# A change to a kernel

A Trainium2 kernel in raw Bass. Each change is traced through the code before it is run; then its result is given, and at the end why.

## The inputs

From the reference program:

~~~python
D_MODEL = 1024
BATCH = 1
SEQ = 256
DEPTH = 2
N_MIXERS = 2
MIX_WIDTH = 2 * D_MODEL
EPS = 1e-6
MEM_LEN = 256
MEM_HEADS = 4
MEM_WIDTH = MIX_WIDTH // 4
MEM_HEAD_DIM = MEM_WIDTH // MEM_HEADS
SSD_HEAD_DIM = 64
SSD_INNER = MIX_WIDTH - MEM_WIDTH
SSD_HEADS = SSD_INNER // SSD_HEAD_DIM
SSD_GROUPS = 4
SSD_HEADS_PER_GROUP = SSD_HEADS // SSD_GROUPS
SSD_STATE = 128
SSD_CONV = 4
SSD_CHUNK = 128
SSD_CONV_DIM = SSD_INNER + 2 * SSD_GROUPS * SSD_STATE
SSD_IN = SSD_INNER + SSD_CONV_DIM + SSD_HEADS + MEM_WIDTH
SB_HEAD_DIM = 128
SB_WIDTH = MIX_WIDTH - MEM_WIDTH
SB_HEADS = SB_WIDTH // SB_HEAD_DIM
SB_BLOCK = 128
SB_IN = 3 * SB_WIDTH + MEM_WIDTH
FFN_HIDDEN = ((-(-8 * D_MODEL // 3) + 255) // 256) * 256
N_SSD_LAYERS = (DEPTH + 1) // 2
N_SB_LAYERS = DEPTH // 2
kernel_name = "hybrid_ssd_stickbreak_memxattn_trunk"
~~~

The reference program's inputs, by name, type and shape:

~~~text
x: float32 [1, 256, 1024]
mem: float32 [1, 256, 1024]
mix_norm_g: float32 [2, 1024]
ffn_norm_g: float32 [2, 1024]
mem_norm_g: float32 [1024]
mem_w_kv: float32 [2, 1024, 1024]
mem_q_norm_g: float32 [2, 128]
mem_k_norm_g: float32 [2, 128]
ssd_w_in: float32 [1, 1024, 4632]
ssd_conv_w: float32 [1, 4, 2560]
ssd_conv_b: float32 [1, 2560]
ssd_dt_bias: float32 [1, 24]
ssd_a_log: float32 [1, 24]
ssd_d: float32 [1, 24]
ssd_norm_g: float32 [1, 1536]
ssd_w_out: float32 [1, 2048, 1024]
sb_w_in: float32 [1, 1024, 5120]
sb_q_norm_g: float32 [1, 128]
sb_k_norm_g: float32 [1, 128]
sb_w_out: float32 [1, 2048, 1024]
ffn_w_gate_up: float32 [2, 1024, 5632]
ffn_w_down: float32 [2, 2816, 1024]
~~~

## The kernel

This version passes the check below. Parts that the changes do not touch are left out, as marked.

~~~python
from contextlib import ExitStack
import concourse.bass as bass
from concourse import mybir
P = 128
SEQ, D, MEM = 256, 1024, 256
TOK = SEQ // P
KT = D // P
MIX = 2 * D
MEM_W = MIX // 4
MEM_HEADS = 4
INNER = MIX - MEM_W
GROUPS, STATE, HP = 4, 128, 64
HEADS = INNER // HP
HPG = HEADS // GROUPS
GW = INNER // GROUPS
CONV = 4
CONV_DIM = INNER + 2 * GROUPS * STATE
SB_HEADS = INNER // P
FFN = ((-(-8 * D // 3) + 255) // 256) * 256
EPS = 1e-6
FT = CONV_DIM // P
MT = MIX // P
HT = FFN // P
SCALE = float(P) ** -0.5
RING = 4
COLS = 512
UNIT_KT = 4
QM0 = INNER + CONV_DIM
DTQ = (HEADS + MEM_W) // 2
XB = INNER
# ... lines 31 to 37 left out
FFN_BLOCKS = FFN // 256
OUT0_ROWS = [12, 0, 14, 2, 4, 6, 8, 10]
OUT1_ROWS = [12, 14, 0, 2, 4, 6, 8, 10]
DOWN_ROWS = list(range(0, HT, 2))
# ... lines 42 to 49 left out
UNITS = U_DOWN1 + len(DOWN_ROWS)
U_SEG = 17
# ... lines 52 to 59 left out
GC = [(g, c) for g in range(GROUPS) for c in range(TOK)]
HEAD_NORMS = ["qm0", "km0", "km1", "qm1", "k0", "k1", "k2", "q0", "q1", "q2"]
PLAN = {u: [] for u in range(-1, UNITS)}
def _plan():
    def at(u, *steps):
        PLAN[u] += steps
    def block_end(name):
        names = [n for n, _, _ in IN0]
        if name in names:
            return U_IN0 + 2 * names.index(name) + 1
        return U_IN1 + 2 * [n for n, _, _ in IN1].index(name) + 1
    def input_transposes(u, p):
        at(u, *[("xT", p, t, h) for t in range(TOK) for h in range(2)])
    at(-1, ("par", 0))
    input_transposes(-1, 0)
    at(1, ("par", 1))
    at(4, ("dt",))
    at(6, ("cs",))
    at(7, ("hT", "qm0", 0), ("hT", "qm0", 1), ("memnorm",))
    at(8, ("csT",))
    for i, u in enumerate((2, 8, 10, 12, 14)):
        for h in range(2):
            at(u + h, ("xb", i, h))
            if i >= 3:
                continue
            at((u if i else 6) + h + 1, ("silu", i, h))
        if i == 0:
            at(7, ("memT", 0, 0), ("memT", 0, 1))
        elif i == 1:
            at(9, ("memT", 1, 0), ("memT", 1, 1))
        elif i == 2:
            at(11, ("Bn",))
        elif i == 3:
            at(12, ("G", 0), ("G", 1))
        if i >= 3:
            at(u + 1, ("xsn", i - 3, 0), ("xsn", i - 3, 1), ("silu", i, 0))
            if i == 3:
                at(u + 2, ("silu", i, 1))
    at(16, ("silu", 4, 1))
    at(17, ("xsn", 2, 0), ("xsn", 2, 1))
    at(17, ("hT", "km0", 0), ("hT", "km0", 1))
    for i in range(len(GC) + 2):
        if 1 <= i <= len(GC):
            at(U_SEG + i, ("seg", *GC[i - 1]), ("segm", *GC[i - 1]))
        if i >= 2:
            g, c = GC[i - 2]
            at(U_SEG + i, ("yd", g, c))
            at(U_SEG + i, ("yo", g) if c else ("st", g))
    def memory_attention(l, u_scores, u_p, u_o):
        for u, (hp, t) in zip(u_scores, [(0, 0), (0, 1), (1, 0), (1, 1)]):
            at(u, ("sc", l, hp, t))
            at(u + 1, ("pn", l, hp, t))
        for hp in range(2):
            at(u_p[2 * hp], ("pT", l, 2 * hp))
            at(u_p[2 * hp + 1], ("pT", l, 2 * hp + 1))
            at(u_o[hp], ("mo", l, hp))
        for steps in PLAN.values():
            if ("mo", l, 0) in steps and ("pT", l, 2) in steps:
                assert steps.index(("mo", l, 0)) < steps.index(("pT", l, 2))
# ... lines 119 to 123 left out
    at(31, *[("yT", j) for j in range(3, 6)])
    input_transposes(U_FFN0 - 1, 1)
    for l, u in ((0, U_FFN0), (1, U_FFN1)):
        for j in range(FFN_BLOCKS):
            at(u + 2 * j + 2, ("ffnT", l, j))
    input_transposes(U_IN1 - 1, 2)
    u = block_end("v0") + 1
    pairs = SB_HEADS // 2
    for i in range(pairs + 1):
        if i < pairs:
            at(u + 2 * i, ("z", 2 * i), ("z", 2 * i + 1))
            at(u + 2 * i + 1, ("zd", 2 * i), ("zd", 2 * i + 1))
        if i > 0:
            b = 2 * i - 1
            at(u + 2 * i, ("sps", b), ("C", b - 1), ("C", b))
            at(u + 2 * i + 1, ("O", b - 1), ("O", b))
    for n in ("qm1", "k0", "k1", "k2", "q0", "q1", "q2"):
        at(block_end(n) + 2, ("hT", n, 0), ("hT", n, 1))
    k = block_end("qm1") + 4
    memory_attention(1, (k, k + 2, k + 2, k + 4), (k + 5, k + 5, k + 8, k + 8), (k + 6, k + 12))
    for n in HEAD_NORMS:
        at(block_end("dtq1" if n == "qm0" else n) + 1, ("hn", n))
    input_transposes(U_FFN1 - 1, 3)
_plan()
NO_BANK = ("gate", "silu", "seg", "segm", "pn", "dt", "memnorm", "sps", "zd", "hn")
EARLY, MIDDLE = ("seg", "pn", "zd", "sps", "hn"), ("segm",)
USES = {s: i for i, s in enumerate(s for u in sorted(PLAN) for s in PLAN[u] if s[0] not in NO_BANK)}
NAT = {"B": ("xb", 0, 1), "qm0": ("hT", "qm0", 1), "C": ("xb", 1, 1), "xs0": ("xb", 2, 1),
       "xs1": ("xb", 3, 1), "xs2": ("xb", 4, 1), "km0": ("hT", "km0", 1), "km1": ("hT", "km1", 1)}
NAT.update({n: ("hT", n, 1) for n in ("qm1", "k0", "k1", "k2", "q0", "q1", "q2")})
NAT_ORDER = list(NAT)
assert HEAD_NORMS == [n for n in NAT_ORDER if n[0] in "kq"]
CONV_TILES = [12, 16, 0, 4, 8]
def trunk(nc, x, mem, mix_norm_g, ffn_norm_g, mem_norm_g, mem_w_kv, mem_q_norm_g, mem_k_norm_g,
          ssd_w_in, ssd_conv_w, ssd_conv_b, ssd_dt_bias, ssd_a_log, ssd_d, ssd_norm_g, ssd_w_out,
          sb_w_in, sb_q_norm_g, sb_k_norm_g, sb_w_out, ffn_w_gate_up, ffn_w_down, out):
    F, R, I32 = mybir.dt.float32, mybir.dt.float32r, mybir.dt.int32
    ACT, ALU, AX = mybir.ActivationFunctionType, mybir.AluOpType, mybir.AxisListType
    ctx = ExitStack()
    with ctx:
        def sb(name, shape, dt=F):
            return ctx.enter_context(nc.sbuf_tensor(name, shape, dt))
        def under(specs):
            guards = [nc.sbuf_tensor(*s) for s in specs]
            made = [g.__enter__() for g in guards]
            for g in reversed(guards):
                g.__exit__(None, None, None)
            return made
        UW = UNIT_KT * COLS
# ... lines 173 to 176 left out
        aT_lo = sb("aT_lo", [P, KT, SEQ], R)
        xr = sb("xr", [P, TOK, D])
        nat = [sb(f"nat{i}", [P, TOK, COLS]) for i in range(2)]
        sq = sb("sq", [P, D])
        hg2 = sb("hg", [P, 2, 4, P])
        hg = [hg2[:, i] for i in range(2)]
# ... lines 183 to 188 left out
        ROWS_A, ROWS_B = 80 + 20 + 8, 16 + 12 + 6
# ... lines 190 to 195 left out
        def cols(n):
            taken[0] += n
            return small[:, taken[0] - n:taken[0]]
# ... lines 199 to 214 left out
        bcT, xsT, bn, gm, xpad, xdte, seg = under(
            [("bcT", [P, 8, SEQ], F), ("xsT", [P, 4, SEQ], F), ("bn", [P, 4, P], F),
             ("gm", [P, GROUPS, 2, P], F), ("xpad", [P, 2, HPG, P], F), ("xdte", [P, GW], F),
             ("seg", [P, 2, HPG, P], F)])
# ... lines 219 to 225 left out
        mT_lo = sb("mT_lo", [P, KT, SEQ], R)
# ... lines 227 to 236 left out
        def qmT(l, h):
            return qmT0[:, h:h + 2, :] if l == 0 else hg[h // 2].rearrange("p (a b) t -> p a (b t)", a=2)
        acc = [[ctx.enter_context(nc.psum_tensor(f"acc{i}{j}", [P, COLS], F)) for j in range(2)]
               for i in range(2)]
        bank = [ctx.enter_context(nc.psum_tensor(f"bank{i}", [P, COLS], F)) for i in range(4)]
        cs_rows = nc.dram_tensor("cs_rows", (TOK * GROUPS, HPG * P), F, kind="Internal").ap()
        sems = {}
        def S(name):
            if name not in sems:
                sems[name] = ctx.enter_context(nc.semaphore(name))
            return sems[name]
        raw_landed = [S(f"raw_landed{i}") for i in range(RING)]
        hi_ready, lo_ready, unit_used = S("hi_ready"), S("lo_ready"), S("unit_used")
        acc_done = S("acc_done")
        acc_free = [S(f"acc_free{i}") for i in range(2)]
        bank_full = [S(f"bank_full{i}") for i in range(4)]
        bank_read = [S(f"bank_read{i}") for i in range(4)]
        def col_unit(w, c0, width, half):
            rows = w[half * UNIT_KT * P:(half + 1) * UNIT_KT * P, c0:c0 + width]
            return rows.rearrange("(t p) n -> p t n", p=P)
        def gate_up_unit(l, j, half):
            return [col_unit(ffn_w_gate_up[l], g * FFN + j * 256, 256, half) for g in range(2)]
        def row_unit(w, kt):
            return w[kt * P:(kt + 2) * P, :].rearrange("(t p) n -> p t n", p=P)
        SRC = []
        for name, c0, width in IN0:
# ... lines 263 to 271 left out
        LANDED = []
        for u, (src, _) in enumerate(SRC):
            LANDED.append((LANDED[u - RING] if u >= RING else 0) + 16 * (2 if isinstance(src, list) else 1))
        PIECES = [2 if u < 2 else 1 for u in range(UNITS)]
        def split_count(u, piece):
            return sum(PIECES[:u]) + piece + 1
        def piece_cols(u, piece):
            n = SRC[u][1] // PIECES[u]
            return slice(piece * n, (piece + 1) * n)
        def wait_landed(eng, u, piece):
            if piece == 0:
                eng.wait_ge(raw_landed[u % RING], LANDED[u])
            else:
                eng.wait_ge(S(f"raw_rest{u}"), 16)
        ENDS = {}
        for i, (name, _, width) in enumerate(IN0):
            ENDS[U_IN0 + 2 * i + 1] = ("block", A_IN0 + i, name, width)
        for i, (name, _, width) in enumerate(IN1):
# ... lines 290 to 300 left out
        def wait_acc(eng, u, j, rows_j=None):
            kind, a = ENDS[u][:2]
            if j == (3 if kind == "rows" else 1):
                eng.wait_ge(unit_used, u + 1)
            else:
                eng.wait_ge(acc_done, done_before[a] + j + 1)
        ROWS_AT = [A_OUT0, A_DOWN0, A_OUT1, A_DOWN1]
        MODE = {}
# ... lines 309 to 317 left out
        def wait_acc_read(eng, a, j):
            eng.wait_ge(acc_free[a % 2], col_free[a] - TOK + j + 1)
        def T(step):
            return bank[USES[step] % 4]
        def wait_full(eng, step):
            eng.wait_ge(bank_full[USES[step] % 4], USES[step] // 4 + 1)
        def wait_read(eng, step):
            eng.wait_ge(bank_read[USES[step] % 4], USES[step] // 4 + 1)
        def filled(step, ins):
            ins.then_inc(bank_full[USES[step] % 4], 1)
        def read(step, ins):
            ins.then_inc(bank_read[USES[step] % 4], 1)
        BLOCK_ACC = {n: A_IN0 + i for i, (n, _, _) in enumerate(IN0)}
        BLOCK_ACC.update({n: A_IN1 + i for i, (n, _, _) in enumerate(IN1)})
        def natb(name):
            return nat[NAT_ORDER.index(name) % 2]
        def each(ap, n):
            return ap.unsqueeze(2).broadcast_to([P, ap.shape[1], n])
        def whole(ap, k):
            return ap.unsqueeze(1).broadcast_to([P, k, ap.shape[1]])
        def heads_of(c, g, n=HPG, first=0):
            at = c * HEADS + g * HPG + first
            return slice(at, at + n)
        def conv_w(j, ft):
            return vcol[:, j * FT + ft:j * FT + ft + 1]
        def conv_b(ft):
            return vcol[:, 80 + ft:81 + ft]
        MIX_G = ROWS_A + ROWS_B
        XT_GAIN = [MIX_G, ROWS_A, MIX_G + KT, ROWS_A + KT, 100]
        NORM_G = ROWS_A + 16
        MQ, MK, SQ_, SK_ = ROWS_A + 28, ROWS_A + 30, ROWS_A + 32, ROWS_A + 33
        def xt_index(step):
            if step[0] == "memT":
                return 4 + 2 * step[1] + step[2]
            _, p, t, h = step
            return (0 if p == 0 else 4 + 4 * p) + 2 * t + h
        def weights(h):
            c = slice(0, SEQ) if h % 2 == 0 else slice(SEQ, SEQ + P)
            return lsb[:, h // 2 % 2 * 2:h // 2 % 2 * 2 + 2, c]
        SC_ORDER = [(l, hp, t) for l in range(2) for hp in range(2) for t in range(TOK)]
        block = ctx.enter_context(nc.Block())
        @block.sync
        def _(sp):
            def x_in(t):
                for h in range(2):
                    c = slice(h * COLS, (h + 1) * COLS)
                    sp.dma_start(xr[:, t, c], x[0, t * P:(t + 1) * P, c]).then_inc(S(f"x_landed{t}{h}"), 16)
            def cs_out():
                wait_read(sp, ("csT",))
                sp.dma_start(cs_rows.rearrange("k (h t) -> (k h) t", h=HPG),
                             vrow[0:TOK * HEADS, 2, :]).then_inc(S("cs_rows_written"), 16)
            def decays_in(i):
                g, c = GC[i]
                sp.wait_ge(S("cs_rows_written"), 16)
                if i >= 3:
                    wait_full(sp, ("yd", *GC[i - 3]))
                k = c * GROUPS + g
                sp.dma_start(segs[i % 3].rearrange("p h t -> p (h t)"),
                             cs_rows[k:k + 1, :].broadcast_to([P, HPG * P])).then_inc(S(f"decays_landed{i % 3}"), 16)
            def piece_in(u, piece):
                src, n = SRC[u]
                dst = raw[u][:, 0:n].rearrange("p (t n) -> p t n", t=UNIT_KT)
                kk = slice(piece * 2, piece * 2 + 2)
                sem = S(f"raw_rest{u}") if piece else raw_landed[u]
                sp.dma_start(dst[:, kk, :], src[:, kk, :]).then_inc(sem, 16)
            x_in(0)
            piece_in(0, 0)
            x_in(1)
            piece_in(0, 1)
            piece_in(1, 0)
            piece_in(1, 1)
            for u in range(2, UNITS):
                if u == RING + 3:
                    for t in range(TOK):
                        sp.dma_start(memn[:, t, :], mem[0, t * P:(t + 1) * P, :]).then_inc(S("mem_landed"), 16)
                src, n = SRC[u]
                if u >= RING:
                    sp.wait_ge(unit_used, u - RING + 1)
                srcs = src if isinstance(src, list) else [src]
                dst = raw[u % RING][:, 0:n].rearrange("p (t g n) -> p t g n", t=srcs[0].shape[1], g=len(srcs))
                for g, part in enumerate(srcs):
                    sp.dma_start(dst[:, :, g, :], part).then_inc(raw_landed[u % RING], 16)
                if u == 8 + RING:
                    cs_out()
                if U_SEG - 1 <= u - RING < U_SEG - 1 + len(GC):
                    decays_in(u - RING - U_SEG + 1)
# ... lines 404 to 451 left out
            def diag_mask(v):
                return nc.gpsimd.tensor_tensor(v, v, whole(tlt[:], 2), ALU.mult)
# ... lines 454 to 472 left out
        def _(act):
            made = [0]
            def link(ins):
                made[0] += 1
                ins.then_inc(S("act_seq"), 1)
                act.wait_ge(S("act_seq"), made[0])
            def f(out_, in_, func=ACT.Copy, **k):
                return nc.scalar.activation(out_, in_, func, **k)
            act.dma_start(vrow[0:16, 2, :], mix_norm_g.rearrange("l (f p) -> (l f) p", p=P)).then_inc(S("gain_landed"), 16)
            act.preload_act_table_set("natural_log_exp_and_others")
            split_at = [0]
            def split_piece(v, piece):
                c = piece_cols(v, piece)
                wait_landed(act, v, piece)
                f(hi[v % RING][:, c], raw[v % RING][:, c]).then_inc(hi_ready, 1)
            def split_to(u):
                while split_at[0] < min(u, UNITS):
                    for piece in range(PIECES[split_at[0]]):
                        split_piece(split_at[0], piece)
                    split_at[0] += 1
            def first_inputs():
                split_piece(0, 0)
                for h in range(2):
                    step_xT(("xT", 0, 0, h))
                split_piece(0, 1)
                for h in range(2):
                    step_xT(("xT", 0, 1, h))
                split_at[0] = 1
                split_to(3)
            ssq_sums = [0]
            def sum_squares(p, src):
                i = ssq_sums[0]
                for t in range(TOK):
                    f(sq[:], src[:, t, :], ACT.Square, accum_out=ssq_x[:, t:t + 1]).then_inc(S("x_ssq"), 1)
                    act.wait_ge(S("x_ssq"), TOK * i + t + 1)
                ssq_sums[0] += 1
            def end_block(u, a, name, width):
                rs = rstd_x[4 if name[1:2] == "m" and name[0] in "kv" else (0 if u < U_OUT0 else 2)]
                if name == "B":
                    act.wait_ge(S("rstd"), 1)
                if name == "km0":
                    act.wait_ge(S("rstd"), 2)
                if name == "qm1":
                    act.wait_ge(S("rstd"), 4)
                if name in NAT_ORDER and NAT_ORDER.index(name) >= 2:
                    wait_full(act, NAT[NAT_ORDER[NAT_ORDER.index(name) - 2]])
                for t in range(TOK):
                    wait_acc(act, u, t)
                    ps, r = acc[a % 2][t], rs[:, t:t + 1]
                    if name == "dtq0":
                        link(f(dtv[:, t * HEADS:(t + 1) * HEADS], ps[:, 0:HEADS], scale=r))
                        last = f(natb("qm0")[:, t, 0:width - HEADS], ps[:, HEADS:width], scale=r)
                    elif name == "dtq1":
                        last = f(natb("qm0")[:, t, DTQ - HEADS:MEM_W], ps[:, 0:width], scale=r)
# ... lines 527 to 538 left out
                if name in HEAD_NORMS:
# ... lines 540 to 542 left out
                    if i:
                        act.wait_ge(S("nat_normed"), i)
                    f(sq[:], natb(name)[:].rearrange("p t n -> p (t n)"), ACT.Square).then_inc(S("squares"), 1)
            def dt_scan():
                act.wait_ge(S("dt_biased"), 1)
                link(f(dta, dtv, ACT.Abs))
                link(f(dta, dta, ACT.Exp, scale=-1.0))
                f(dta, dta, ACT.Ln, bias=1.0).then_inc(S("dt_log"), 1)
                act.wait_ge(S("head_vectors_landed"), 48)
                f(alog_b, alog_b, ACT.Exp).then_inc(S("dt_log"), 1)
            def step_xT(step):
                i = xt_index(step)
                mem_ = step[0] == "memT"
                t, h = step[-2:]
                dst = (mT_hi if mem_ else aT_hi)[:, 4 * h:4 * h + 4, t * P:(t + 1) * P]
                act.wait_ge(S("hg"), i + 1)
                f(dst, hg[i % 2]).then_inc(S("aT_hi"), 1)
            def conv_first(i, h):
                step, n = ("xb", i, h), 2 * i + h
                ft = CONV_TILES[i] + 2 * h
                wait_full(act, step)
                if n == 0:
                    wait_read(act, ("par", 1))
                if n >= 2:
                    act.wait_ge(S("conv_silu"), n - 1)
                for q in range(2):
                    last = f(conv[n % 2][:, q, :], T(step)[:, q * SEQ:(q + 1) * SEQ], ACT.Identity,
                             scale=conv_w(3, ft + q), bias=conv_b(ft + q))
                last.then_inc(S("conv_first"), 1)
            def conv_silu(i, h):
                wait_read(act, ("xb", i, h))
                if i >= 3 and h == 0:
                    wait_full(act, ("xsn", i - 3, 1))
                dst = bcT[:, 4 * i + 2 * h:4 * i + 2 * h + 2, :] if i < 2 else xsT[:, 2 * h:2 * h + 2, :]
                f(dst, conv[h][:], ACT.Silu).then_inc(S("conv_silu"), 1)
            def steps(step):
                kind = step[0]
                if kind in ("xT", "memT"):
                    step_xT(step)
                elif kind == "dt":
                    dt_scan()
                elif kind == "memnorm":
                    act.wait_ge(S("mem_landed"), 32)
                    sum_squares(4, memn)
                elif kind == "cs":
                    wait_read(act, step)
                    f(dte, dte, ACT.Exp).then_inc(S("cs_exp"), 1)
                    f(ecs, cs[:, HEADS:2 * HEADS], ACT.Exp).then_inc(S("cs_exp"), 1)
                elif kind == "hT":
                    _, name, h = step
                    if name[:2] == "qm":
                        l = int(name[2])
                        dst, gain = qmT(l, 2 * h), vcol[:, MQ + l:MQ + l + 1]
                    elif name[:2] == "km":
                        l = int(name[2])
                        dst, gain = kmT[l][:, 2 * h:2 * h + 2, :], vcol[:, MK + l:MK + l + 1]
# ... lines 599 to 602 left out
                    wait_full(act, step)
                    read(step, f(dst.rearrange("p h t -> p (h t)"), T(step)[:], scale=gain))
                elif kind == "xb":
                    conv_first(step[1], step[2])
                elif kind == "silu":
                    conv_silu(step[1], step[2])
                elif kind == "xsn":
# ... lines 610 to 626 left out
                elif kind == "gate":
                    half = step[1]
                    if half == 0:
                        wait_acc_read(act, BLOCK_ACC["z0"], 1)
                        for t in range(TOK):
                            f(zs[:, t, 0:COLS], zs[:, t, 0:COLS], ACT.Silu).then_inc(S("z_silu"), 1)
                    for g in (2 * half, 2 * half + 1):
                        act.wait_ge(S("gated"), g + 1)
# ... lines 635 to 701 left out
            for u in range(-1, UNITS):
                if u == -1 or u in ENDS and ENDS[u][0] == "rows":
# ... lines 704 to 714 left out
                    if u == -1:
                        for t in range(TOK):
                            for h in range(2):
                                act.wait_ge(S(f"x_landed{t}{h}"), 16)
                        sum_squares(0, xr)
                    else:
# ... lines 721 to 748 left out
            for t in range(TOK):
                for h in range(2):
                    act.wait_ge(S("x_added"), 13 + 2 * t + h)
                    c = slice(h * COLS, (h + 1) * COLS)
                    act.dma_start(out[0, t * P:(t + 1) * P, c], xr[:, t, c]).then_inc(S("out_written"), 16)
            act.wait_ge(S("out_written"), 64)
        @block.vector
        def _(dve):
            made = [0]
            def link(ins):
                made[0] += 1
                ins.then_inc(S("dve_seq"), 1)
                dve.wait_ge(S("dve_seq"), made[0])
            v = nc.vector
            split_at = [0]
            def split_piece(w, piece):
                c = piece_cols(w, piece)
                dve.wait_ge(hi_ready, split_count(w, piece))
                v.tensor_tensor(lo[w % RING][:, c], raw[w % RING][:, c],
                                hi[w % RING][:, c].bitcast(F), ALU.subtract).then_inc(lo_ready, 1)
            def split_to(u):
                while split_at[0] < min(u, UNITS):
                    for piece in range(PIECES[split_at[0]]):
                        split_piece(split_at[0], piece)
                    split_at[0] += 1
            def rsqrt(dst, ssq, n, count, done, nth):
                a, h, t = v8[:, 0:n], h8[:, 0:n], t8[:, 0:n]
# ... lines 776 to 782 left out
                    last = v.scalar_tensor_tensor(dst, t, 1.5, dst, ALU.add, ALU.mult)
                    if i < 2:
                        link(last)
                last.then_inc(done, 1)
                dve.wait_ge(done, nth)
            def row_norm(p, i):
                dve.wait_ge(S("x_ssq"), TOK * i)
                rsqrt(rstd_x[p], ssq_x, 2, D, S("rstd"), i)
            def input_gain(step):
                h = step[-1]
                g0 = XT_GAIN[4 if step[0] == "memT" else step[1]] + 4 * h
                wait_full(dve, step)
                v.tensor_tensor(hg[h], T(step)[:].rearrange("p (k t) -> p k t", k=4),
                                each(vcol[:, g0:g0 + 4], P), ALU.mult).then_inc(S("hg"), 1)
            def input_lo(step):
                mem_, (t, h) = step[0] == "memT", step[-2:]
                sl = (slice(None), slice(4 * h, 4 * h + 4), slice(t * P, (t + 1) * P))
                dve.wait_ge(S("aT_hi"), xt_index(step) + 1)
                read(step, v.tensor_tensor((mT_lo if mem_ else aT_lo)[sl], hg[h],
                                           (mT_hi if mem_ else aT_hi)[sl].bitcast(F), ALU.subtract))
            def input_tile(first):
                halves = [first[:-1] + (h,) for h in range(2)]
                for step in halves:
                    input_gain(step)
                for step in halves:
                    input_lo(step)
            def first_inputs():
                input_gain(("xT", 0, 0, 0))
                input_gain(("xT", 0, 0, 1))
                split_piece(0, 0)
                input_lo(("xT", 0, 0, 0))
                wait_read(dve, ("xT", 0, 0, 0))
                input_gain(("xT", 0, 1, 0))
                split_piece(0, 1)
                input_lo(("xT", 0, 1, 0))
                input_lo(("xT", 0, 0, 1))
                wait_read(dve, ("xT", 0, 0, 1))
                input_gain(("xT", 0, 1, 1))
                input_lo(("xT", 0, 1, 1))
                split_at[0] = 1
                split_to(3)
            def steps(step):
                kind = step[0]
                if kind == "par" and step[1] == 0:
                    wait_full(dve, step)
                    read(step, v.tensor_copy(vcol[:, MIX_G:MIX_G + 16], T(step)[:, 0:16]))
                    wait_read(dve, step)
                elif kind == "par":
                    wait_full(dve, step)
                    link(v.tensor_copy(vcol[:, 0:ROWS_A], T(step)[:, 0:ROWS_A]))
                    read(step, v.tensor_copy(vcol[:, ROWS_A:ROWS_A + ROWS_B], T(step)[:, P:P + ROWS_B]))
                    wait_read(dve, step)
                    link(v.tensor_scalar(gq_scaled, vcol[:, SQ_:SQ_ + 1], SCALE, None, ALU.mult))
                elif kind == "memT" and step[2] == 0:
                    input_tile(step)
                elif kind == "memnorm":
                    row_norm(4, 2)
                elif kind == "dt":
                    dve.wait_ge(S("head_vectors_landed"), 48)
                    for t in range(TOK):
# ... lines 843 to 845 left out
                    dve.wait_ge(S("dt_log"), 2)
                    link(v.scalar_tensor_tensor(dt, dtv, 0.0, dta, ALU.max, ALU.add))
                    v.scalar_tensor_tensor(da.rearrange("p (t h) -> p t h", t=TOK),
                                           dt.rearrange("p (t h) -> p t h", t=TOK), -1.0,
                                           whole(alog_b, TOK), ALU.mult, ALU.mult).then_inc(S("da"), 1)
                elif kind == "cs":
# ... lines 852 to 854 left out
                    dve.wait_ge(S("cs_exp"), 2)
                    v.tensor_tensor(dte, dte, dt[:, 0:HEADS], ALU.mult).then_inc(S("dtdte"), 1)
                elif kind == "xb":
                    _, i, h = step
# ... lines 859 to 909 left out
                elif kind == "gate":
                    half = step[1]
                    if half == 0:
                        dve.wait_ge(S("z_silu"), TOK)
                    wait_acc_read(dve, BLOCK_ACC[("z1", "z2")[half]], 1)
                    dve.wait_ge(S("y_whole"), 2 * half + 2)
                    for g in (2 * half, 2 * half + 1):
                        s = slice(g * GW, (g + 1) * GW)
                        v.tensor_tensor(y[:, :, s], y[:, :, s], zs[:, :, s], ALU.mult).then_inc(S("gated"), 1)
                    dve.wait_ge(S("y_ssq"), TOK * 2 * (half + 1))
                    ryh = ry[:, 4 * half:4 * half + 4]
                    rsqrt(ryh, ssqy[:, 4 * half:4 * half + 4], 4, GW, S("y_rstd"), half + 1)
# ... lines 922 to 994 left out
            def head_norm(name):
                i = HEAD_NORMS.index(name)
                dve.wait_ge(S("squares"), i + 1)
                link(v.reduce_sum(ssq8, sq[:].rearrange("p (h n) -> p h n", n=P), axis=AX.X))
                rsqrt(r8, ssq8, 8, P, S("head_rstd"), i + 1)
                b = natb(name)[:].rearrange("p t (h n) -> p (t h) n", n=P)
                v.tensor_tensor(b, b, each(r8, P), ALU.mult).then_inc(S("nat_normed"), 1)
            for u in range(-1, UNITS):
                if u == -1:
                    steps(("par", 0))
# ... lines 1005 to 1018 left out
                            input_tile(("xT", i, t, 0))
# ... lines 1020 to 1043 left out
                for step in PLAN[u]:
                    if step[0] not in EARLY + MIDDLE:
                        steps(step)
        @block.tensor
        def _(pe):
            mm = nc.tensor.matmul
            def begin(step):
                i = USES[step]
                if i >= 4:
                    pe.wait_ge(bank_read[i % 4], i // 4)
                return bank[i % 4]
            def tr(dst, src):
                return nc.tensor.transpose(dst, src, ident[:])
            def products(ps, stat_hi, stat_lo, mov_hi, mov_lo, first, last):
                mm(ps, stat_hi, mov_lo, start=first, stop=False)
                mm(ps, stat_hi, mov_hi, start=False, stop=False)
                return mm(ps, stat_lo, mov_hi, start=False, stop=last)
            def wait_acc_free(a, j):
                b = a - 2
                if b < 0:
                    return
                if b in MODE:
                    _, i, t = MODE[b]
                    pe.wait_ge(S("x_added"), 4 * i + 2 * t + j + 1)
                else:
                    wait_acc_read(pe, b, j)
            def col_products(u, a, half, t, width, act_hi, act_lo):
                s = u % RING
                if half == 0:
                    wait_acc_free(a, t)
                per = UNIT_KT // PIECES[u]
                for k in range(UNIT_KT):
                    if k % per == 0:
                        pe.wait_ge(lo_ready, split_count(u, k // per))
                    kt = half * UNIT_KT + k
                    tt, w = slice(t * P, (t + 1) * P), slice(k * width, (k + 1) * width)
                    last = products(acc[a % 2][t][:, 0:width], act_hi[:, kt, tt], act_lo[:, kt, tt],
                                    hi[s][:, w], lo[s][:, w], kt == 0, kt == KT - 1)
                return last
            def row_products(u, a, kt0, t, first, final, act_hi, act_lo):
                s = u % RING
                pe.wait_ge(lo_ready, split_count(u, 0))
                for h in range(2):
                    if first:
                        wait_acc_free(a + t, h)
                    for k in range(2):
                        tt, w = slice(t * P, (t + 1) * P), slice(k * D + h * COLS, k * D + (h + 1) * COLS)
                        last = products(acc[(a + t) % 2][h][:], act_hi[:, kt0 + k, tt], act_lo[:, kt0 + k, tt],
                                        hi[s][:, w], lo[s][:, w], first and k == 0, final and k == 1)
                    if final and (t, h) != (1, 1):
                        last.then_inc(acc_done, 1)
                return last
            def steps(step):
                kind = step[0]
                if kind in NO_BANK:
                    return
                b = begin(step)
# ... lines 1101 to 1109 left out
                elif kind == "xT":
                    _, p, t, h = step
                    if p == 0:
                        pe.wait_ge(S(f"x_landed{t}{h}"), 16)
                    else:
                        pe.wait_ge(S("x_added"), 4 * (p - 1) + 2 * t + h + 1)
# ... lines 1116 to 1129 left out
                elif kind == "hT":
                    _, name, h = step
                    pe.wait_ge(S("nat_normed"), HEAD_NORMS.index(name) + 1)
                    for q in range(2):
                        for t in range(TOK):
# ... lines 1135 to 1186 left out
                elif kind == "sc":
                    _, l, hp, t = step
                    for h in range(2):
                        wait_read(pe, ("hT", f"km{l}", h))
                        wait_read(pe, ("hT", f"qm{l}", h))
                    for h in range(2):
                        hh = 2 * hp + h
# ... lines 1194 to 1218 left out
                elif kind == "z":
                    h = step[1]
                    for n in ("k", "q"):
                        wait_read(pe, ("hT", f"{n}{h // 4}", h % 4 // 2))
                    mm(b[:, 0:SEQ], kT[:, h, 0:P], qT[:, h, :], start=True, stop=True)
                    last = mm(b[:, SEQ:SEQ + P], kT[:, h, P:SEQ], qT[:, h, P:SEQ], start=True, stop=True)
                elif kind == "C":
# ... lines 1226 to 1229 left out
                    n = SEQ if h % 2 == 0 else P
                    c = slice(0, SEQ) if h % 2 == 0 else slice(SEQ, SEQ + P)
                    sums_ = b[:, 0:2 * n].rearrange("p (h t) -> p h t", t=n)
                    for i, part in enumerate(sp_parts):
                        last = mm(sums_, tgt_r[:], part[:, :, c], start=(i == 0), stop=(h % 2 == 1 and i == 1))
                    if h % 2 == 0:
                        for i, part in enumerate(sp_parts):
# ... lines 1237 to 1240 left out
                    pe.wait_ge(S("w_masked"), h // 2 * 2 + 2)
                    if h % 4 == 0:
                        wait_acc_read_all(BLOCK_ACC[f"v{h // 4}"])
                    mm(b[:, 0:SEQ], vn[:, 0, h * P:(h + 1) * P], w[:, 0:SEQ], start=True, stop=False)
                    last = mm(b[:, P:SEQ], vn[:, 1, h * P:(h + 1) * P], w[:, SEQ:SEQ + P], start=False, stop=True)
                filled(step, last)
            def wait_acc_read_all(a):
                for t in range(TOK):
                    wait_acc_read(pe, a, t)
            def inputs_ready(p, t):
                for h in range(2):
                    wait_read(pe, ("memT", t, h) if p == 4 else ("xT", p, t, h))
            def column_phase(u0, a0, p, widths, memory=()):
                for i, width in enumerate(widths):
                    u, a = u0 + 2 * i, a0 + i
                    operand = (mT_hi, mT_lo) if i in memory else (aT_hi, aT_lo)
                    if p == i == 0:
                        for half in range(2):
                            for t in range(TOK):
                                wait_read(pe, ("xT", 0, t, half))
                                last = col_products(u + half, a, half, t, width, *operand)
                                if half == 1 and t == 0:
                                    last.then_inc(acc_done, 1)
                            last.then_inc(unit_used, 1)
                            for step in PLAN[u + half]:
                                steps(step)
                        continue
                    if i == 0:
                        inputs_ready(p, 0)
                        col_products(u, a, 0, 0, width, *operand)
                        for h in range(2):
                            steps(("xT", p, 1, h))
                        col_products(u + 1, a, 1, 0, width, *operand).then_inc(acc_done, 1)
                        inputs_ready(p, 1)
                        col_products(u, a, 0, 1, width, *operand).then_inc(unit_used, 1)
                        for step in PLAN[u]:
                            steps(step)
                        col_products(u + 1, a, 1, 1, width, *operand).then_inc(unit_used, 1)
                        for step in PLAN[u + 1]:
                            steps(step)
                        continue
                    if memory and i == min(memory):
                        for t in range(TOK):
                            inputs_ready(4, t)
                    for half in range(2):
                        last = col_products(u + half, a, half, 0, width, *operand)
                        if half == 1:
                            last.then_inc(acc_done, 1)
                        col_products(u + half, a, half, 1, width, *operand).then_inc(unit_used, 1)
                        for step in PLAN[u + half]:
                            steps(step)
            def row_phase(u0, a0, p, rows, needs, act_hi, act_lo):
                def part(i, t):
                    return row_products(u0 + i, a0, rows[i], t, i == 0, i == len(rows) - 1, act_hi, act_lo)
                n = len(rows)
                for i in range(n - 2):
                    for step in needs(rows[i]):
                        wait_read(pe, step)
                    part(i, 0)
                    part(i, 1).then_inc(unit_used, 1)
                    for step in PLAN[u0 + i]:
                        steps(step)
                for i in (n - 2, n - 1):
                    for step in needs(rows[i]):
                        wait_read(pe, step)
                    part(i, 0)
                part(n - 2, 1).then_inc(unit_used, 1)
                for h in range(2 if p else 0):
                    steps(("xT", p, 0, h))
                part(n - 1, 1).then_inc(unit_used, 1)
            def keep_warm(n):
                for _ in range(n):
                    mm(acc[1][0][:, 0:P], ones[:], ones[:], start=True, stop=True)
            pe.wait_ge(S("ones_made"), 1)
            keep_warm(7)
            for step in PLAN[-1]:
                steps(step)
                if step == ("xT", 0, 0, 1):
                    keep_warm(4)
            keep_warm(2)
            column_phase(U_IN0, A_IN0, 0, [b[2] for b in IN0], [i for i, b in enumerate(IN0) if b[0][1:2] == "m"])
            row_phase(U_OUT0, A_OUT0, 1, OUT0_ROWS,
                      lambda kt: [("mo", 0, (kt - 12) // 2)] if kt >= 12 else [("yT", kt // 2)], oT_hi0, oT_lo0)
            column_phase(U_FFN0, A_FFN0, 1, [COLS] * FFN_BLOCKS)
            row_phase(U_DOWN0, A_DOWN0, 2, DOWN_ROWS, lambda kt: [("ffnT", 0, kt // 2)], uT_hi, uT_lo)
            column_phase(U_IN1, A_IN1, 2, [b[2] for b in IN1])
            row_phase(U_OUT1, A_OUT1, 3, OUT1_ROWS,
                      lambda kt: [("mo", 1, (kt - 12) // 2)] if kt >= 12 else [("O", kt), ("O", kt + 1)],
                      oT_hi1, oT_lo1)
            column_phase(U_FFN1, A_FFN1, 3, [COLS] * FFN_BLOCKS)
            row_phase(U_DOWN1, A_DOWN1, None, DOWN_ROWS, lambda kt: [("ffnT", 1, kt // 2)], uT_hi, uT_lo)
_INS = ["x", "mem", "mix_norm_g", "ffn_norm_g", "mem_norm_g", "mem_w_kv", "mem_q_norm_g", "mem_k_norm_g",
        "ssd_w_in", "ssd_conv_w", "ssd_conv_b", "ssd_dt_bias", "ssd_a_log", "ssd_d", "ssd_norm_g", "ssd_w_out",
        "sb_w_in", "sb_q_norm_g", "sb_k_norm_g", "sb_w_out", "ffn_w_gate_up", "ffn_w_down"]
def kernel(**inputs):
# ... lines 1336 to 1340 left out
    for name in _INS:
        a = np.ascontiguousarray(inputs[name])
        arrays[f"in_{name}"] = a
        args.append(nc.dram_tensor(f"in_{name}", a.shape, mybir.dt.from_np(a.dtype), kind="ExternalInput").ap())
    out = nc.dram_tensor("out", (1, SEQ, D), mybir.dt.float32, kind="ExternalOutput").ap()
# ... lines 1346 to 1348 left out
~~~

## The check

Each version is built for the chip and then run in the instruction-level simulator with its race detector on. The run must end, and the outputs must be finite and agree with the reference within bounds. A version can fail by a data race, a semaphore race, a deadlock, NaN or inf, wrong values, a read of memory that it has not written, or a refusal by the build. The simulator fills memory that was never written with NaN and refuses most reads of bytes that still belong to an earlier tile.

## Change 1, to the kernel above

~~~diff
--- before.py
+++ after.py
@@ -71,15 +71,17 @@
     def input_transposes(u, p):
         at(u, *[("xT", p, t, h) for t in range(TOK) for h in range(2)])
     at(-1, ("par", 0))
-    input_transposes(-1, 0)
+    at(-1, *[("xT", 0, t, h) for h in range(2) for t in range(TOK)])
     at(1, ("par", 1))
     at(4, ("dt",))
     at(6, ("cs",))
-    at(7, ("hT", "qm0", 0), ("hT", "qm0", 1), ("memnorm",))
+    at(7, ("hT", "qm0", 0), ("hT", "qm0", 1))
+    at(8, ("memsq",))
+    at(12, ("memnorm",))
     at(8, ("csT",))
     for i, u in enumerate((2, 8, 10, 12, 14)):
         for h in range(2):
-            at(u + h, ("xb", i, h))
+            at(u + (h if i else 3 * h), ("xb", i, h))
             if i >= 3:
                 continue
             at((u if i else 6) + h + 1, ("silu", i, h))
@@ -145,7 +147,7 @@
         at(block_end("dtq1" if n == "qm0" else n) + 1, ("hn", n))
     input_transposes(U_FFN1 - 1, 3)
 _plan()
-NO_BANK = ("gate", "silu", "seg", "segm", "pn", "dt", "memnorm", "sps", "zd", "hn")
+NO_BANK = ("gate", "silu", "seg", "segm", "pn", "dt", "memsq", "memnorm", "sps", "zd", "hn")
 EARLY, MIDDLE = ("seg", "pn", "zd", "sps", "hn"), ("segm",)
 USES = {s: i for i, s in enumerate(s for u in sorted(PLAN) for s in PLAN[u] if s[0] not in NO_BANK)}
 NAT = {"B": ("xb", 0, 1), "qm0": ("hT", "qm0", 1), "C": ("xb", 1, 1), "xs0": ("xb", 2, 1),
@@ -350,7 +352,7 @@
             if step[0] == "memT":
                 return 4 + 2 * step[1] + step[2]
             _, p, t, h = step
-            return (0 if p == 0 else 4 + 4 * p) + 2 * t + h
+            return 2 * h + t if p == 0 else 4 + 4 * p + 2 * t + h
         def weights(h):
             c = slice(0, SEQ) if h % 2 == 0 else slice(SEQ, SEQ + P)
             return lsb[:, h // 2 % 2 * 2:h // 2 % 2 * 2 + 2, c]
@@ -358,10 +360,9 @@
         block = ctx.enter_context(nc.Block())
         @block.sync
         def _(sp):
-            def x_in(t):
-                for h in range(2):
-                    c = slice(h * COLS, (h + 1) * COLS)
-                    sp.dma_start(xr[:, t, c], x[0, t * P:(t + 1) * P, c]).then_inc(S(f"x_landed{t}{h}"), 16)
+            def x_in(t, h):
+                c = slice(h * COLS, (h + 1) * COLS)
+                sp.dma_start(xr[:, t, c], x[0, t * P:(t + 1) * P, c]).then_inc(S(f"x_landed{t}{h}"), 16)
             def cs_out():
                 wait_read(sp, ("csT",))
                 sp.dma_start(cs_rows.rearrange("k (h t) -> (k h) t", h=HPG),
@@ -380,12 +381,10 @@
                 kk = slice(piece * 2, piece * 2 + 2)
                 sem = S(f"raw_rest{u}") if piece else raw_landed[u]
                 sp.dma_start(dst[:, kk, :], src[:, kk, :]).then_inc(sem, 16)
-            x_in(0)
-            piece_in(0, 0)
-            x_in(1)
-            piece_in(0, 1)
-            piece_in(1, 0)
-            piece_in(1, 1)
+            for half in range(2):
+                for t in range(TOK):
+                    x_in(t, half)
+                    piece_in(half, t)
             for u in range(2, UNITS):
                 if u == RING + 3:
                     for t in range(TOK):
@@ -492,13 +491,15 @@
                     split_at[0] += 1
             def first_inputs():
                 split_piece(0, 0)
-                for h in range(2):
-                    step_xT(("xT", 0, 0, h))
+                step_xT(("xT", 0, 0, 0))
                 split_piece(0, 1)
-                for h in range(2):
-                    step_xT(("xT", 0, 1, h))
-                split_at[0] = 1
-                split_to(3)
+                split_piece(1, 0)
+                step_xT(("xT", 0, 1, 0))
+                step_xT(("xT", 0, 0, 1))
+                split_piece(1, 1)
+                step_xT(("xT", 0, 1, 1))
+                split_at[0] = 2
+                split_to(4)
             ssq_sums = [0]
             def sum_squares(p, src):
                 i = ssq_sums[0]
@@ -581,8 +582,9 @@
                     step_xT(step)
                 elif kind == "dt":
                     dt_scan()
-                elif kind == "memnorm":
+                elif kind == "memsq":
                     act.wait_ge(S("mem_landed"), 32)
+                    act.wait_ge(S("nat_normed"), 1)
                     sum_squares(4, memn)
                 elif kind == "cs":
                     wait_read(act, step)
@@ -808,19 +810,21 @@
                     input_lo(step)
             def first_inputs():
                 input_gain(("xT", 0, 0, 0))
-                input_gain(("xT", 0, 0, 1))
                 split_piece(0, 0)
                 input_lo(("xT", 0, 0, 0))
+                split_piece(0, 1)
+                input_gain(("xT", 0, 1, 0))
                 wait_read(dve, ("xT", 0, 0, 0))
-                input_gain(("xT", 0, 1, 0))
-                split_piece(0, 1)
+                input_gain(("xT", 0, 0, 1))
                 input_lo(("xT", 0, 1, 0))
+                wait_read(dve, ("xT", 0, 1, 0))
+                input_gain(("xT", 0, 1, 1))
+                split_piece(1, 0)
                 input_lo(("xT", 0, 0, 1))
-                wait_read(dve, ("xT", 0, 0, 1))
-                input_gain(("xT", 0, 1, 1))
+                split_piece(1, 1)
                 input_lo(("xT", 0, 1, 1))
-                split_at[0] = 1
-                split_to(3)
+                split_at[0] = 2
+                split_to(4)
             def steps(step):
                 kind = step[0]
                 if kind == "par" and step[1] == 0:
@@ -1067,12 +1071,12 @@
                     pe.wait_ge(S("x_added"), 4 * i + 2 * t + j + 1)
                 else:
                     wait_acc_read(pe, b, j)
-            def col_products(u, a, half, t, width, act_hi, act_lo):
+            def col_products(u, a, half, t, width, act_hi, act_lo, ks=range(UNIT_KT)):
                 s = u % RING
-                if half == 0:
+                if half == 0 and ks[0] == 0:
                     wait_acc_free(a, t)
                 per = UNIT_KT // PIECES[u]
-                for k in range(UNIT_KT):
+                for k in ks:
                     if k % per == 0:
                         pe.wait_ge(lo_ready, split_count(u, k // per))
                     kt = half * UNIT_KT + k
@@ -1250,20 +1254,28 @@
             def inputs_ready(p, t):
                 for h in range(2):
                     wait_read(pe, ("memT", t, h) if p == 4 else ("xT", p, t, h))
+            def first_block(u, a, width, act_hi, act_lo):
+                wait_read(pe, ("xT", 0, 0, 0))
+                col_products(u, a, 0, 0, width, act_hi, act_lo, (0, 1))
+                steps(("xT", 0, 0, 1))
+                col_products(u, a, 0, 0, width, act_hi, act_lo, (2, 3))
+                steps(("xT", 0, 1, 1))
+                wait_read(pe, ("xT", 0, 1, 0))
+                col_products(u, a, 0, 1, width, act_hi, act_lo).then_inc(unit_used, 1)
+                for step in PLAN[u]:
+                    steps(step)
+                wait_read(pe, ("xT", 0, 0, 1))
+                col_products(u + 1, a, 1, 0, width, act_hi, act_lo).then_inc(acc_done, 1)
+                wait_read(pe, ("xT", 0, 1, 1))
+                col_products(u + 1, a, 1, 1, width, act_hi, act_lo).then_inc(unit_used, 1)
+                for step in PLAN[u + 1]:
+                    steps(step)
             def column_phase(u0, a0, p, widths, memory=()):
                 for i, width in enumerate(widths):
                     u, a = u0 + 2 * i, a0 + i
                     operand = (mT_hi, mT_lo) if i in memory else (aT_hi, aT_lo)
                     if p == i == 0:
-                        for half in range(2):
-                            for t in range(TOK):
-                                wait_read(pe, ("xT", 0, t, half))
-                                last = col_products(u + half, a, half, t, width, *operand)
-                                if half == 1 and t == 0:
-                                    last.then_inc(acc_done, 1)
-                            last.then_inc(unit_used, 1)
-                            for step in PLAN[u + half]:
-                                steps(step)
+                        first_block(u, a, width, *operand)
                         continue
                     if i == 0:
                         inputs_ready(p, 0)
@@ -1313,11 +1325,11 @@
                     mm(acc[1][0][:, 0:P], ones[:], ones[:], start=True, stop=True)
             pe.wait_ge(S("ones_made"), 1)
             keep_warm(7)
-            for step in PLAN[-1]:
-                steps(step)
-                if step == ("xT", 0, 0, 1):
-                    keep_warm(4)
-            keep_warm(2)
+            steps(("par", 0))
+            steps(("xT", 0, 0, 0))
+            keep_warm(6)
+            steps(("xT", 0, 1, 0))
+            keep_warm(4)
             column_phase(U_IN0, A_IN0, 0, [b[2] for b in IN0], [i for i, b in enumerate(IN0) if b[0][1:2] == "m"])
             row_phase(U_OUT0, A_OUT0, 1, OUT0_ROWS,
                       lambda kt: [("mo", 0, (kt - 12) // 2)] if kt >= 12 else [("yT", kt // 2)], oT_hi0, oT_lo0)
~~~

### Trace

1. The hunks in order.
- `_plan`: the first four `xT` steps go to half-major order, `memsq` is split off at unit 8, `memnorm` moves to 12, and `("xb", 0, 1)` moves from unit 3 to 5.
- `NO_BANK`: gains `memsq`.
- `xt_index`: p = 0 becomes `2 * h + t`; this index drives semaphores `hg` and `aT_hi`, and the choice of buffer `hg[i % 2]`.
- Sync: `x_in(t, h)` interleaved with `piece_in(half, t)`.
- ACT: `first_inputs` reordered, `memsq` gains a wait on `nat_normed`.
- DVE: `first_inputs` reordered.
- PE: `col_products` gets `ks`, `first_block` is new, and the warm-up on `acc[1][0]` is rearranged.

2. Bank numbering. PLAN[-1] now gives par = 0, (0,0,0) = 1, (0,1,0) = 2, (0,0,1) = 3, (0,1,1) = 4, in tuple form (p,t,h). The banks are 0, 1, 2, 3, 0. PE issues par, 000, 010, 001, 011, which is the same order. `begin(("xT",0,1,1))` waits for `bank_read[0] >= 1`, met by the read of par. USES and issue order agree.

3. DMA. The order is x00, unit 0 piece 0, x10, unit 0 piece 1, x01, unit 1 piece 0, x11, unit 1 piece 1 (x written as t,h). Each x quarter has its own semaphore, and the second piece of each unit has `raw_rest{u}`. Destinations are disjoint. Nothing here shares a count.

4. Counting the splits. PIECES is 2, 2, 1, ..., so `split_count` gives 1, 2 for unit 0 and 3, 4 for unit 1. ACT emits (0,0), (0,1), (1,0), (1,1), then `split_to(4)` from 2: units 2 and 3. DVE does the same order. Ring slots 0 to 3 are used once each, so no reuse arises.

5. The new index against the buffers. For p = 0: 000 → 0, 010 → 1, 001 → 2, 011 → 3. ACT has `act.wait_ge(S("hg"), i + 1)` and `f(dst, hg[i % 2])`. DVE, in `input_gain`, has `v.tensor_tensor(hg[h], ...)` with `h = step[-1]`, and `input_lo` subtracts from `hg[h]`. Do both engines choose the same buffer? Formerly i = 2t + h, hence i % 2 = h. Now i % 2 = t for p = 0:
- 000: DVE writes hg[0], ACT reads hg[0].
- 010: DVE writes hg[0], ACT reads hg[1].
- 001: DVE writes hg[1], ACT reads hg[0].
- 011: DVE writes hg[1], ACT reads hg[1].
Neither `input_gain` nor `input_lo` is touched by the diff, and both are printed in full. The middle two steps mismatch.

6. Following the mismatch in time. DVE runs: gain 000 (hg[0], count 1), split 0/0, lo 000 (waits `aT_hi >= 1`), split 0/1, gain 010 (hg[0], count 2), wait_read 000, gain 001 (hg[1], count 3), lo 010 (waits `aT_hi >= 2`). ACT runs: split 0/0, cast 000, split 0/1, split 1/0, then cast 010: waits `hg >= 2` and reads hg[1]. Gain 001 writes the same hg[1]. Is anything between them? ACT waits only for count 2, and gain 001 posts count 3, so the write need not precede the read. In the other direction DVE's last wait before gain 001 is `wait_read` of 000 and `wait_full` of 001. PE's transpose of 001 follows k = 0, 1 of unit 0, which depends on `lo_ready` 1 and the read of 000, not on `aT_hi` 2. So the read need not precede the write either. The two accesses to hg[1] are unordered: a data race on SBUF.

7. Could hg[1] be read unwritten first? On printed lines nothing writes hg[1] before gain 001. ACT's cast 010 comes after split 1/0, which needs the unit 1 piece 0 DMA, queued behind x01. By sizes, x01 is 256 KiB and that piece 512 KiB, so gain 001 often lands before ACT arrives; on a slower PE path ACT reads unwritten bytes. That depends on timing, while the missing order holds always.

8. The remaining steps in this routine. Cast 001 (i = 2) waits `hg >= 3` and reads hg[0], which holds the gain of 010. Then DVE's gain 011 writes hg[1] before `input_lo(("xT",0,0,1))` reads hg[1], so lo 001 uses the data of 011. Even without the race, aT_hi for tile 1 half 0 and tile 0 half 1 would hold another step's values. The low parts would be their residues against hg, so hi plus lo is roughly what hg held at the lo step: 010 may be repaired to float32r rounding, but 001 sums to the product of 011. Wrong values would follow as well.

9. Does the DVE wait pattern order gain 010 against lo 000? Both use hg[0], lo 000 reading and gain 010 writing, with only split 0/1 between, its `hi_ready` wait and the `wait_full` of 010. The removed placement had `wait_read(dve, ("xT", 0, 0, 0))` before gain 010; it now stands after. VectorE is a strict FIFO by the Trainium skill's PSUM page, but that page's statement is not a completion fence, so this is a second possible complaint of the same class.

10. Deadlock. Gain 001 needs the PE transpose after `lo_ready` 1. Lo 010 needs cast 010, which needs splits 0/1 and 1/0 on ACT, both DMA-fed. Gain 011 waits for bank 0's second fill; PE reaches it after k = 2, 3 with `lo_ready` 2. Lo 001 needs `aT_hi` 3, cast after `hg` 3. Cast 011 needs `hg` 4. No cycle.

11. `first_block`. Tile 0 half 0 starts accumulation at kt = 0 and continues with k = 2, 3; the transposes between use banks 3 and 0, not acc. `acc_done` is incremented once and `unit_used` twice, as before. Warm-up writes acc[1][0] only, on PE itself.

12. `memsq`. The new wait `nat_normed >= 1` is posted by head_norm of qm0, whose transposes already sit at unit 7. `row_norm(4, 2)` waits for `x_ssq` 4, and km0 needs `rstd` 2. Part of the unit loop is left out, so the exact unit order there is not judged. The moved `("xb", 0, 1)` keeps conv order 0, 1, and silu (0,1) stays at unit 8, after it.

13. Weighing. The hg mismatch is met in the first microseconds on every schedule. The unordered pair is gain 001's write and cast 010's read of hg[1]. Reading unwritten bytes is possible but timing-bound, and wrong values come later. The forecast is a failure by data race.

Verdict before the run: it fails with a data race (chance of passing: 3 in 100).

### Result

The version read memory that it had not written, or went out of bounds.

~~~text
RuntimeError: Attempt to read data for sbuf tensor hg (id: 24) accessed memory that's uninitialized
~~~

## Trying a fix

Step 5 found the mismatch and step 7 this symptom: the cast of 010 reads `hg[1]`, part of the `hg` (id: 24) named in the message, unwritten. A repair must make `input_gain` and `input_lo` pick ACT's buffer, `xt_index(step) % 2`; changing ACT instead would leave 000 and 010 sharing `hg[0]`.

~~~diff
--- before.py
+++ after.py
@@ -795,5 +795,5 @@
                 g0 = XT_GAIN[4 if step[0] == "memT" else step[1]] + 4 * h
                 wait_full(dve, step)
-                v.tensor_tensor(hg[h], T(step)[:].rearrange("p (k t) -> p k t", k=4),
+                v.tensor_tensor(hg[xt_index(step) % 2], T(step)[:].rearrange("p (k t) -> p k t", k=4),
                                 each(vcol[:, g0:g0 + 4], P), ALU.mult).then_inc(S("hg"), 1)
             def input_lo(step):
@@ -801,5 +801,5 @@
                 sl = (slice(None), slice(4 * h, 4 * h + 4), slice(t * P, (t + 1) * P))
                 dve.wait_ge(S("aT_hi"), xt_index(step) + 1)
-                read(step, v.tensor_tensor((mT_lo if mem_ else aT_lo)[sl], hg[h],
+                read(step, v.tensor_tensor((mT_lo if mem_ else aT_lo)[sl], hg[xt_index(step) % 2],
                                            (mT_hi if mem_ else aT_hi)[sl].bitcast(F), ALU.subtract))
             def input_tile(first):
~~~

Steps 000, 010, 001, 011 now use `hg[0]`, `hg[1]`, `hg[0]`, `hg[1]` on both engines. Each second write follows a `wait_read` of the step that last used the buffer, and that step's low part follows its cast. Later indices keep parity `h`. No count or space changes. The remaining risk is a fault hidden behind this one, chiefly the moved `memsq` and `("xb", 0, 1)` against left-out lines; a pass is likely. Chance of passing: 85 in 100.

The patched version passed the check.

The run confirms that the mismatch of buffers was the fault; the patched version was not run on a chip. The patch cures it, gives up no part of the change and adds no wait. The try names `hg[1]` where the message names only the whole tensor; the waits single it out. The "must" of the try was too strict: ScalarE could instead choose by `h` if VectorE's order changed with it. In the order printed, the gain of 011 would then overwrite `hg[1]` before the residue of 001 reads it. No run tested the moved `memsq` and `("xb", 0, 1)` alone. No further printed place needs mending.

## Why change 1 failed

Writer, cast and residue of one step must use the same buffer. Before the change the index of the first four steps was `2 * t + h`, whose parity is `h`, so `hg[h]` on VectorE and `hg[i % 2]` on ScalarE agreed. The change made it `2 * h + t`, whose parity is `t`, and only ScalarE followed.

A chip would be harmed too (not run): the cast of index 2 reads the gain of index 1, and its residue comes from the data of index 3.

The trace in hindsight. The cause was reached in step 5; steps 7 and 13 went wrong in ranking its effect. Step 7 put the DMA behind `split_piece(1, 0)` against the gain of `("xT", 0, 0, 1)` and said that the gain "often lands before ACT arrives", without timing the TensorE path. That gain also needs TensorE's `wait_read(pe, ("xT", 0, 0, 0))`, the products with `(0, 1)` and then `steps(("xT", 0, 0, 1))`. The printed counts showed that two increments of `hg` guarantee no write to `hg[1]` at all, so a read of unwritten bytes was at least as near as the race report.

The missing order found in step 6 is real in the failing code, though this run did not report it. Step 9's second complaint, `hg[0]` rewritten after the residue of index 0 with no wait on it, is absent in the patched version: index 1 uses `hg[1]`. The wrong values of step 8 are likewise gone there. Steps 10 to 12 hold on the printed lines.

To carry over. When a change renumbers steps whose index selects a double buffer on one engine, check that every writer and reader on the other engines still picks the same buffer for each step. Where a wait count admits a read before the buffer's first write, weigh an uninitialised read as well as a race.
